# A change to a kernel

A Trainium2 kernel in raw Bass. Each change is traced through the code before it is run; then its result is given, and at the end why.

## The inputs

From the reference program:

~~~python
D_MODEL = 1024
BATCH = 1
SEQ = 512
DEPTH = 2
GRID_W = 64
CTX_LEN = 256
EPS = 1e-6
F_GROUPS = 4
F_GROUP_DIM = D_MODEL // 16
F_WIDTH = F_GROUPS * F_GROUP_DIM
M_HEADS = 4
M_HEAD_DIM = 3 * D_MODEL // 32
M_WIDTH = M_HEADS * M_HEAD_DIM
M_CHUNK = 64
K_CONV = 5
A_HEADS = 4
A_NOPE = 64
A_ROPE = 32
A_V = 3 * D_MODEL // 32
A_WIDTH = A_HEADS * A_V
Q_LORA = D_MODEL // 4
KV_LORA = D_MODEL // 8
Q_BLOCK = 128
ROPE_THETA = 10000.0
MLP_HIDDEN = 4 * D_MODEL
IN_WIDTHS = (F_WIDTH, M_WIDTH, M_WIDTH, M_WIDTH, M_WIDTH, 4 * M_HEADS, Q_LORA, KV_LORA, A_ROPE)
IN_WIDTH = F_WIDTH + 4 * M_WIDTH + 4 * M_HEADS + Q_LORA + KV_LORA + A_ROPE
MIX_WIDTH = F_WIDTH + M_WIDTH + A_WIDTH
HEAD_DIM = 64
A_Q_HEADS = 8
A_KV_HEADS = 2
B_GROUPS = ((128, 1), (512, 4), (2048, 16))
B_HEADS = 4
N_B = len(B_GROUPS)
D_FF = 4 * D_MODEL
A_Q_W = A_Q_HEADS * HEAD_DIM
A_KV_W = A_KV_HEADS * HEAD_DIM
B_W = B_HEADS * HEAD_DIM
IN_W = sum(IN_SIZES)
_drawn_inputs = setup_inputs
def setup_inputs(seed=0):
    out = dict(first_inputs(seed))
    for name, value in second_inputs(seed + 1).items():
        if name != "x":
            out[name + "_2"] = value
    return out
def setup_inputs(seed=0):
    import zlib
    import numpy as np
    out = dict(_drawn_inputs(seed))
    spreads = {}
    factors = {'g_norm1': 8.0,
     'g_norm2': 4.667,
     'g_mlstm': 8.0,
     'g_q_norm': 8.0,
     'g_kv_norm': 8.0,
     'g_final': 3.007,
     'g_mix_2': 4.308,
     'q_norm_a_2': 8.0,
     'k_norm_a_2': 8.0,
     'q_norm_b_2': 8.0,
     'k_norm_b_2': 8.0}
    for name, (base, spread) in spreads.items():
        noise = np.random.default_rng([zlib.crc32(name.encode()), seed]).standard_normal(out[name].shape)
        drawn = base * np.exp(spread * noise) if base else spread * noise
        out[name] = __import__('jax').numpy.asarray(drawn.astype(out[name].dtype))
    for name, factor in factors.items():
        out[name] = (out[name] * factor).astype(out[name].dtype)
    return out
~~~

## The kernel

This version passes the check below. Parts that the changes do not touch are left out, as marked.

~~~python
from contextlib import ExitStack, contextmanager
import concourse.bass as bass
from concourse import mybir
P = 128
D = 1024
KC = D // P
S = 512
C = 256
T_ALL = S + C
NT = S // P
NTC = T_ALL // P
EPS = 1e-6
MH, MD = 4, 96
NOPE, ROPE, AV = 64, 32, 96
# ... lines 15 to 20 left out
PCOLS = 128
NEG = -1e30
PB, PG1, PG2, PGQ, PGKV, PBI, PBF, PCONV, PGM = 0, 48, 56, 64, 66, 67, 68, 69, 109
PQA, PKA, PQB = 64, 65, 66
MODT = 24
MASK_COLS = 2 * 448 + 2 * P
# ... lines 27 to 33 stand in the diff
ACT = mybir.ActivationFunctionType
AX = mybir.AxisListType
class Tally:
# ... lines 37 to 45 left out
    def next(self, key, k=1):
        self.count[key] = self.count.get(key, 0) + k
        return self._value(key)
    def now(self, key, more=0):
        return self._value(key) + more
# ... lines 51 to 70 left out
def program(nc, io, per_pass):
    with ExitStack() as ctx:
# ... lines 73 to 86 left out
        ones = sb("ones", [P, P])
        prm = sb("prm", [P, PCOLS])
        cact = sb("cact", [P, 4, KC, 2])
        mod = sb("mod", [P, 48, 2])
        gain = sb("gain", [P, 2, KC, 2])
        gfin = sb("gfin", [P, KC])
        eps = sb("eps", [P, 1])
        small = sb("small", [P, 80])
        mxg = sb("mxg", [P, 32])
        pp = [ctx.enter_context(nc.psum_tensor(f"pair{i}", [P, PAIR_COLS], F32)) for i in range(4)]
# ... lines 97 to 100 left out
        def area(off, *shape, parts=P):
            n = 1
            for s in shape:
                n *= s
            assert off + n <= ARENA, (off, shape)
            v = arena[0:parts, off:off + n]
            if len(shape) == 2:
                v = v.rearrange("p (a b) -> p a b", b=shape[1])
            if len(shape) == 3:
                v = v.rearrange("p (a b c) -> p a b c", b=shape[1], c=shape[2])
            return v
# ... lines 112 to 114 left out
        tile_used = sem("tile_used")
        job_act = sem("job_for_act")
        job_dve = sem("job_for_dve")
        pair_free = [sem(f"pair_free{i}") for i in range(4)]
# ... lines 119 to 121 left out
        own_dve = sem("own_dve")
# ... lines 123 to 125 left out
        mod_used = sem("mod_used")
        act_dve = sem("act_dve")
        act_pool = sem("act_pool")
        act_pe = sem("act_pe")
        dve_act = sem("dve_act")
        dve_pe = sem("dve_pe")
# ... lines 132 to 141 left out
        sq_free = sem("square_free")
# ... lines 143 to 157 left out
        last_sq = sem("last_square")
# ... lines 159 to 184 left out
        fold_ring = [area(4 * T_ALL + i * S, 2, 256) for i in range(MOD_RING)]
        n_sq = [area(i * T_ALL, T_ALL) for i in range(2)]
# ... lines 187 to 192 stand in the diff
        f_v = area(1536, NTC, 512)
        f_c = area(8 * T_ALL, 2, NT, S)
# ... lines 195 to 275 left out
        gate = [area(i * KC * S, KC, S) for i in range(2)]
# ... lines 277 to 284 left out
        def bank(b):
            return pp[b // 2][:, (b % 2) * S:(b % 2 + 1) * S]
# ... lines 287 to 309 left out
        def dil_mask(n):
            at, k = ((0, 448), (448, 448), (896, P), (896 + P, P))[n]
# ... lines 312 to 316 left out
        def parts_of(n):
            return [(0, S // 2), (S // 2, S)] if n == S else [(0, S), (S, n)]
# ... lines 319 to 324 left out
        def halves(v):
            return v.rearrange("p (a b) -> p a b", b=256)
# ... lines 327 to 350 left out
        def _(sp):
# ... lines 352 to 364 left out
            sp.wait_ge(mod_used, MOD_FIRST + 12)
# ... lines 366 to 370 left out
            sp.wait_ge(mod_used, MOD_FIRST + 15)
# ... lines 372 to 378 left out
            sp.wait_ge(phase, N_PHASES * 4)
# ... lines 380 to 382 left out
        def _(pe):
            t = Tally(pe, "pe", per_pass)
            pe.sem_inc(tile_used, 2)
            pe.sem_inc(mod_used, MOD_FIRST)
# ... lines 387 to 390 left out
            def barrier():
                pe.drain().then_inc(phase, 1)
                pe.wait_ge(phase, t.next(phase, 4))
                pe.sem_inc(phase_seen, 1)
            def take_pair(p):
                pe.wait_ge(pair_free[p], t.next(pair_free[p]))
            def pair_read(p):
                pe.wait_ge(pair_free[p], t.now(pair_free[p], 1))
            def tile():
                slot = t.tile % 2
                t.tile += 1
                pe.wait_ge(w_lo_done, t.next("w_pe") + 2)
                return w_hi[slot], w_lo[slot]
            def passes(w, r):
                return ((w[0], r[0]), (w[0], r[1]), (w[1], r[0]))
            def feature_job(w, kc, rows, c0, m, width, rhs, n, p, signal, k_wait=None):
                take_pair(p)
                for k in range(kc):
                    if k_wait:
                        k_wait(k)
                    for i, (a, b) in enumerate(passes(w, rhs)):
                        for lo, hi in segments(n):
                            mm = pe.matmul(pp[p][0:m, lo:hi], a[0:rows, k * width + c0:k * width + c0 + m],
# ... lines 414 to 427 stand in the diff
                    c, p = q % per, tail_pair(f, q)
                    take_pair(p)
                    for k in range(kc):
                        if q == per and k == kc // 2 and f == 6:
                            sums(n, 0)
                        for i, (x_, y_) in enumerate(passes(w, rhs)):
                            mm = pe.matmul(pp[p][:, 0:b - a], x_[0:rows, k * width + c * P:k * width + (c + 1) * P],
                                           y_[0:rows, k, a:b], start=(k == 0 and i == 0), stop=(k == kc - 1 and i == 2))
                    mm.then_inc(tile_used if q == 2 * per - 1 else job_dve, 1)
# ... lines 437 to 451 stand in the diff
                                mm = pe.matmul(out[:, a:b], x_[:, k * 256 + c * P:k * 256 + (c + 1) * P], y_[:, k, a:b],
                                               start=(k == 0 and i == 0), stop=(k == KC - 1 and i == 2))
                            if k == KC - 1 and b == n:
                                mm.then_inc(signals[c], 1)
            def first_jobs(w, outs, n, signals):
                for k in range(KC):
                    h_wait(k)
                    for c, out in enumerate(outs):
                        for i, (a, b) in enumerate(passes(w, H)):
                            for lo, hi in segments(n):
                                mm = pe.matmul(out[:, lo:hi], a[:, k * 256 + c * P:k * 256 + (c + 1) * P], b[:, k, lo:hi],
                                               start=(k == 0 and i == 0), stop=(k == KC - 1 and i == 2))
                        if k == KC - 1:
                            mm.then_inc(signals[c], 1)
# ... lines 466 to 471 left out
            U, H = (u_hi, u_lo), (h_hi, h_lo)
# ... lines 473 to 486 left out
            def first_mod():
                pe.wait_ge(dve_pe, t.next(dve_pe))
                rows = (pp[0], pp[1], pp[0], pp[2])
                def folded(f):
                    pe.wait_ge(fold_done, f + 1)
                    for c in range(2):
                        for v in range(2):
                            at = S + (MODT - MOD_FOLD + f) * 4 + c * 2 + v
# ... lines 495 to 513 left out
            def turn(g, rows, blocks):
                pe.wait_ge(rows_in, t.next(rows_in))
                for c in range(blocks):
                    at = S + 16 * g + 2 * c
                    mm = pe.transpose(pp[3][:, at:at + 2], rows[:, c * P:(c + 1) * P], ident[0:2, 0:2])
                mm.then_inc(rows_turned, 1)
            def norm(n):
                barrier()
                pe.wait_ge(dve_pe, t.next(dve_pe))
                plain_job(0, [(pp[0][:, a:b], ones[:], n_acc[:, a:b], True, False) for a, b in segments(n)], None)
                pe.wait_ge(last_sq, t.next(last_sq))
                for a, b in segments(n):
                    mm = pe.matmul(pp[0][:, a:b], ones[:], n_sq[1][:, a:b], start=False, stop=True)
                mm.then_inc(job_act, 1)
# ... lines 528 to 561 left out
            def mlp_group(n, layer, i, first_group, last=False):
                def folds():
                    for s in range(MOD_RING):
                        pe.wait_ge(mod_folded, t.next(mod_folded) + MOD_RING)
                        folded_products(MOD_RING, i, s, fold_ring[s], 2 if layer == 0 else 1).then_inc(mod_used, 1)
                for half in range(2):
                    w = tile()
                    if first_group and half == 0:
                        take_pair(0)
                        take_pair(1)
                        halved_first_jobs(w, (pp[0], pp[1]), n, n, (job_act, tile_used))
                        continue
                    for c in range(2):
                        feature_job(w, KC, P, c * P, P, 256, H, n, (2 * half + c) % 3, tile_used if c else job_act)
                for half in range(2):
# ... lines 577 to 588 stand in the diff
                    folds()
            def mlp(n, layer):
# ... lines 591 to 624 left out
            def mlstm(n):
                ctx_q = n > S
                barrier()
# ... lines 628 to 634 left out
                pe.wait_ge(dve_pe, t.next(dve_pe))
# ... lines 636 to 653 left out
                for h in range(MH):
# ... lines 655 to 671 left out
                    for j in range(NTC):
# ... lines 673 to 676 left out
                        for d in range(2):
                            pe.wait_ge(weighted, t.next(weighted))
                            for lo, hi in spans(j, d, ctx_q)[0]:
                                for at in range(lo, hi, P):
                                    i = at // P
                                    col = i * 97 if i < NT else S + (i - NT) * 97
# ... lines 683 to 694 left out
            def mla(n):
# ... lines 696 to 717 left out
                def keys(i, p):
                    at = 2 * MH * P + i * P
                    plain_job(p, [(pp[p][:, a:b], a_hw[:, at:at + P], a_ckv[:, a:b], True, True)
                                  for a, b in segments(T_ALL)], job_act)
                def values(i, p):
                    at = 2 * MH * P + MH * NOPE
# ... lines 724 to 830 left out
            def bank_rope(slot, sq, qg):
# ... lines 832 to 835 left out
                pe.matmul(bank(3), b_perm, qg, start=True, stop=True).then_inc(job_dve, 1)
            def gqa(layer):
# ... lines 838 to 845 left out
                def turned():
# ... lines 847 to 849 left out
                    mm.then_inc(job_act, 1)
                def maxima(j, part=range(NT)):
                    if 0 in part:
                        pe.wait_ge(rope_done, t.next(rope_done) + 2)
                    halves = gqa_halves(j)
# ... lines 855 to 862 left out
                def scores(s):
                    j, c = s // NT, s % NT
                    halves = gqa_halves(j)
# ... lines 866 to 876 left out
                def outputs(s):
# ... lines 878 to 881 left out
                    for kv in range(2):
                        mm = pe.matmul(bank(4 + 2 * (j % 2) + kv), g_va[kv][:, c, :], g_p[s % 3][:, kv, :],
                                       start=(c == 0), stop=(c == NT - 1))
# ... lines 885 to 894 stand in the diff
                bank_rope(0, g_sq[0], g_qg[0])
                w = tile()
                bank_product(w, 0, 256, 0, job_act)
                bank_rope(1, g_sq[1], g_qg[1])
                bank_product(w, P, 256, 1, tile_used)
                bank_rope(0, g_sq[0], g_qg[0])
                t.next(rope_done)
                early, late = range(2), range(2, NT)
# ... lines 903 to 910 left out
                by_feature(w, range(4, KC)).then_inc(tile_used, 1)
# ... lines 912 to 916 left out
                pe.wait_ge(max_done, t.now(max_done, 2))
# ... lines 918 to 930 left out
            def dilated():
# ... lines 932 to 938 left out
                def scores(n, b, by_key):
# ... lines 940 to 945 left out
                    for at, width, c, w in dil_blocks(n):
                        for fixed, window in ((hi[0], hi[1]), (lo[0], hi[1]), (hi[0], lo[1])):
                            for hh in range(2):
                                rows = slice(64 * hh, 64 * hh + 64)
# ... lines 950 to 969 left out
                def shifted(n, b):
# ... lines 971 to 973 left out
                    for at, width, shift in parts:
                        for hh in range(2):
                            rows = slice(64 * hh, 64 * hh + 2)
# ... lines 977 to 1070 left out
            def gates():
# ... lines 1072 to 1077 left out
                pe.wait_ge(dve_pe, t.next(dve_pe))
                for _ in range(4):
                    w = tile()
                    for c in range(2):
# ... lines 1082 to 1088 left out
                        mm.then_inc(tile_used if c else job_dve, 1)
# ... lines 1090 to 1097 left out
            barrier()
            first_mod()
            norm(T_ALL)
            norm_mod()
            for layer in range(2):
                n = T_ALL if layer == 0 else S
                fourier(n)
# ... lines 1105 to 1112 stand in the diff
                gates()
                mlp(S, layer)
            barrier()
        @block.scalar
        def _(act):
# ... lines 1118 to 1121 left out
            def barrier():
                act.drain().then_inc(phase, 1)
                act.wait_ge(phase, t.next(phase, 4))
                act.sem_inc(phase_seen, 1)
            def finish(ins, *signals):
                ins.then_inc(own_act, 1)
                act.wait_ge(own_act, t.next(own_act))
                for s in signals:
                    act.sem_inc(s, 1)
            def split():
# ... lines 1132 to 1134 left out
                act.wait_ge(tile_used, t.next("split"))
                act.activation(w_hi[slot][:], raw[slot][:], ACT.Copy).then_inc(w_hi_done, 1)
            def job(last=False, ahead=0):
                if last:
                    act.wait_ge(tile_used, t.now("split", 1 - ahead))
                else:
                    act.wait_ge(job_act, t.next(job_act))
            def rsqrt_mean(out, psum, width, p, to=act_dve):
                finish(act.activation(out, psum, ACT.Ln, bias=eps[0:out.shape[0], 0:1], scale=1.0 / width),
                       *([pair_free[p]] if p is not None else []))
                act.activation(out, out, ACT.Exp, scale=-0.5).then_inc(to, 1)
# ... lines 1146 to 1151 left out
            def first_mod():
                act.dma_start(prm[:], io["prm"][0]).then_inc(const_in["prm"], 16)
# ... lines 1154 to 1156 left out
                act.activation(cact[:], cvec, ACT.Exp, scale=-1.0).then_inc(act_dve, 1)
# ... lines 1158 to 1160 left out
                def rows(g, p):
                    act.wait_ge(mod_used, MOD_FIRST + 4 * (g + 1))
# ... lines 1163 to 1179 left out
            def late_rows():
                act.wait_ge(mod_used, MOD_FIRST + 18)
# ... lines 1182 to 1184 left out
                finish(act.activation(rows_last, pp[3][0:2, 0:S], ACT.Copy), pair_free[3], rows_in)
            def square(j, n):
# ... lines 1187 to 1197 stand in the diff
                    act.activation(h_hi[:, j, a:b], n_t[j % 4][:, a:b], ACT.Identity,
                                   bias=mod[:, 24 * which + j, s:s + 1]).then_inc(act_dve, 1)
                for part, (a, b) in enumerate(parts_of(n)):
                    s = part if n > S else 0
                    def late_squares(at):
                        if part:
# ... lines 1204 to 1218 stand in the diff
                        high(j, a, b, s)
                        if j:
                            late_squares(j - 1)
            def norm(n, which=None, fresh=False):
                if fresh:
                    for j in range(KC):
                        square(j, n)
                barrier()
                job()
                if which is None:
                    rsqrt_mean(n_r[:, 0:n], pp[0][:, 0:n], D, 0)
                    return
                finish(act.activation(n_r[:, 0:n], pp[0][:, 0:n], ACT.Ln, bias=eps[:, 0:1], scale=1.0 / D), pair_free[0])
                act.activation(n_r[:, 0:n], n_r[:, 0:n], ACT.Exp, scale=-0.5).then_inc(act_dve, 1)
                for j in range(KC):
                    act.wait_ge(dve_act, t.next(dve_act))
                    for s, (a, b) in enumerate(segments(n)):
                        ins = act.activation(h_hi[:, j, a:b], n_t[j % 4][:, a:b], ACT.Identity,
                                             bias=mod[:, 24 * which + j, s:s + 1])
                    ins.then_inc(act_dve, 1)
            def mlp(n, layer):
# ... lines 1240 to 1242 left out
                def group(i, last):
# ... lines 1244 to 1246 left out
                    for half in range(2):
                        split()
                        for c in range(2):
                            job(last=c == 1)
                            act.wait_ge(hid_full, t.next(hid_full))
                            p = (2 * half + c) % 3
                            finish(act.activation(m_r[c][:, 0:n], pp[p][:, 0:n], ACT.Relu), pair_free[p])
                            act.activation(u_hi[:, 2 * half + c, 0:n], m_r[c][:, 0:n], ACT.Square).then_inc(hid_hi, 1)
                    for half in range(2):
                        split()
                        if half:
# ... lines 1258 to 1266 stand in the diff
                        load_ring(0, s)
                group(0, False)
# ... lines 1269 to 1273 left out
            def fourier(n):
# ... lines 1275 to 1278 left out
                for c in range(2):
                    job()
                    act.activation(u_hi[:, c, 0:n], pp[c][:, 0:n], ACT.Copy).then_inc(act_dve, 1)
                split()
            def mlstm(n):
                ctx_q = n > S
                nt = n // P
                barrier()
# ... lines 1287 to 1294 left out
                act.activation(ga, ga, ACT.Ln, bias=ones[0:36, 0:1]).then_inc(act_dve, 1)
# ... lines 1296 to 1304 left out
                act.activation(emc.rearrange("p a b -> p (a b)"), pp[1][:, 0:NTC * 36], ACT.Exp).then_inc(pair_free[1], 1)
                barrier()
# ... lines 1307 to 1312 left out
                def silu(a):
                    lo = 0 if a or ctx_q else 258
                    act.activation(ce[a][:, lo:770], co[a][:, lo:770], ACT.Sigmoid).then_inc(act_dve, 1)
# ... lines 1316 to 1335 left out
                for h in range(MH):
# ... lines 1337 to 1354 left out
                    for j in range(NTC):
# ... lines 1356 to 1360 left out
                        for d in range(2):
                            row = 32 * d + h
                            for src, lo, hi in decay_parts(j, d, ctx_q):
                                ins = act.activation(dec[d][j % 2][:, lo:hi], src[:, lo:hi], ACT.Exp,
                                                     bias=ac[:, j, row:row + 1])
# ... lines 1366 to 1418 left out
                def sums(h):
                    act.wait_ge(mla_used, t.now("mla_base") + NTC * (h + 1) + 3)
                    for i in range(3):
                        ins = act.activation(a_sum[32 * i:32 * i + 32, 0:n], pp[2 + h % 2][96:128, 0:n], ACT.Copy)
                    ins.then_inc(act_dve, 1)
# ... lines 1424 to 1468 left out
            def gqa():
# ... lines 1470 to 1501 left out
                def sums(j):
                    act.wait_ge(st_used, t.now("st_base") + 4 * (j + 1) + 3)
                    act.activation(g_sum[0:64, :], bank(4 + 2 * (j % 2))[64:128, :], ACT.Copy)
                    act.activation(g_sum[64:128, :], bank(5 + 2 * (j % 2))[0:64, :], ACT.Copy).then_inc(act_dve, 1)
# ... lines 1506 to 1521 left out
            def dilated():
# ... lines 1523 to 1548 left out
                def probs(pr, n, b):
# ... lines 1550 to 1552 left out
                    finish(act.activation(d_p[(4 * pr + n) % 3][:, :, 0:k], dil_unit(b)[:, :, 0:k], ACT.Exp,
                                          scale=64 ** -0.5),
                           dl_probs, *((pair_free[2], pair_free[3]) if b else (dl_unit_free,)))
                def sums():
                    act.wait_ge(dl_used, t.next(dl_used, 4) + 3)
                    act.activation(d_sum[0:64], halves(bank(6)[64:128, :]), ACT.Copy)
                    act.activation(d_sum[64:128], halves(bank(7)[0:64, :]), ACT.Copy).then_inc(act_dve, 1)
# ... lines 1560 to 1608 left out
                act.wait_ge(dve_act, t.next(dve_act))
                high(1)
            def gates():
# ... lines 1612 to 1622 left out
                for i in range(4):
                    split()
                    for c in range(2):
                        act.wait_ge(dve_act, t.next(dve_act))
                        act.activation(h_hi[:, 2 * i + c, 0:S], mx_f[2 * c], ACT.Copy).then_inc(act_dve, 1)
# ... lines 1628 to 1635 left out
            act.dma_start(gfin[:], io["gfin"]).then_inc(const_in["start"], 16)
            barrier()
            first_mod()
            split()
            for layer in range(2):
                n = T_ALL if layer == 0 else S
                if layer == 0:
                    norm(T_ALL, 0)
                    late_rows()
                else:
                    halved_norm(T_ALL, 4, 0, early=fourier_constants)
                fourier(n)
                mlstm(n)
# ... lines 1649 to 1660 stand in the diff
                halved_norm(S, 6, 1)
                mlp(S, layer)
            barrier()
        @block.vector
        def _(dve):
            t = Tally(dve, "dve", per_pass)
            dve.sem_inc(w_lo_done, 2)
            dve.sem_inc(sq_free, 2)
# ... lines 1669 to 1676 left out
            def barrier():
                dve.drain().then_inc(phase, 1)
                dve.wait_ge(phase, t.next(phase, 4))
                dve.sem_inc(phase_seen, 1)
            def finish(ins, *signals):
                ins.then_inc(own_dve, 1)
                dve.wait_ge(own_dve, t.next(own_dve))
                for s in signals:
                    dve.sem_inc(s, 1)
# ... lines 1686 to 1692 left out
            def job(last=False):
                if last:
                    dve.wait_ge(tile_used, t.now("split", 1))
                else:
# ... lines 1697 to 1703 stand in the diff
                if not squares:
                    ins.then_inc(pair_free[p], 1)
# ... lines 1706 to 1723 stand in the diff
                for _ in range(tiles):
                    split()
                    for c in range(per_tile):
                        job(last=c == per_tile - 1)
                        residual(j, n, j % 2, 0, squares)
# ... lines 1729 to 1740 left out
            def first_mod():
# ... lines 1742 to 1763 left out
                t.next(mod_used, MOD_EARLY + MOD_NORM)
                dve.wait_ge(const_in["prm"], t.next("prm", 16))
                dve.wait_ge(rows_turned, 3)
                set_half(0, PG1)
            def set_half(which, col):
                at = 24 * which
                finish(dve.tensor_tensor(mod[:, at:at + 24, :],
                                         pp[3][:, S + 48 * which:S + 48 * which + 48].rearrange("p (a b) -> p a b", b=2),
                                         prm[:, PB + at:PB + at + 24].unsqueeze(2).to_broadcast([P, 24, 2]), ALU.add))
                dve.scalar_tensor_tensor(gain[:, which], mod[:, at + 8:at + 16, :], 1.0,
                                         prm[:, col:col + 8].unsqueeze(2).to_broadcast([P, 8, 2]), ALU.add, ALU.mult)
# ... lines 1775 to 1783 stand in the diff
                    job(last=part == 1 and j == KC - 1)
                    finish(dve.scalar_tensor_tensor(x[:, j, a:b], pp[p][:, 0:b - a], mod[:, 16 + 24 * gate + j, s:s + 1],
                                                    x[:, j, a:b], ALU.mult, ALU.add), pair_free[p], x_done)
# ... lines 1787 to 1801 stand in the diff
                    heard()
                    dve.scalar_tensor_tensor(h_lo[:, j, a:b], n_t[j % 4][:, a:b], mod[:, 24 * which + j, s:s + 1],
                                             H32[:, j, a:b], ALU.add, ALU.subtract).then_inc(h_ready, 1)
                def late_residuals(at):
                    for j in range(f, KC):
                        if late[j] == at:
                            part_residual(j, 1)
                            if j == KC - 1:
                                dve.sem_inc(sq_free, 1)
                                if modulated:
                                    set_half(1, PG2)
                def late_adds(at):
                    for j in range(f, KC - 1):
                        if late[j] == at:
                            part_add(j, 1)
# ... lines 1817 to 1823 stand in the diff
                late_residuals(-1)
                late_adds(-1)
# ... lines 1826 to 1832 stand in the diff
                        low(j, part)
                        if j + 2 < KC:
# ... lines 1835 to 1840 left out
            def norm(n, which=None, fresh=False):
                if fresh:
                    for j in range(KC):
                        add_square(j, n)
                barrier()
                heard()
                if which is None:
                    for j in range(KC):
                        finish(dve.scalar_tensor_tensor(x[:, j, 0:n], x[:, j, 0:n], gfin[:, j:j + 1], n_r[:, 0:n],
                                                        ALU.mult, ALU.mult), x_done)
                    return
                def scaled(j):
                    if j >= 4:
                        dve.wait_ge(h_ready, t.now(h_ready) - (KC - j + 3))
                    for s, (a, b) in enumerate(segments(n)):
                        ins = dve.scalar_tensor_tensor(n_t[j % 4][:, a:b], x[:, j, a:b], gain[:, which, j, s:s + 1],
                                                       n_r[:, a:b], ALU.mult, ALU.mult)
                    ins.then_inc(dve_act, 1)
                def low(j):
                    heard()
                    for s, (a, b) in enumerate(segments(n)):
                        ins = dve.scalar_tensor_tensor(h_lo[:, j, a:b], n_t[j % 4][:, a:b],
                                                       mod[:, 24 * which + j, s:s + 1], H32[:, j, a:b],
                                                       ALU.add, ALU.subtract)
                    ins.then_inc(h_ready, 1)
                t.next(h_ready, KC)
                scaled(0)
                scaled(1)
                for j in range(KC):
                    low(j)
                    if j + 2 < KC:
                        scaled(j + 2)
            def mlp(n, layer):
                def ring_fold(s):
                    if layer < 3:
                        dve.wait_ge(mod_used, t.next(mod_used) + MOD_FIRST - MOD_RING)
                        fold(layer + 1, s, mod_ring[s], fold_ring[s], 2 if layer == 0 else 1, mod_folded)
                def group(last):
                    for half in range(2):
                        split()
                        for c in range(2):
# ... lines 1882 to 1885 left out
                            dve.tensor_tensor(u_lo[:, 2 * half + c, 0:n], m_f[c][:, 0:n], U32[:, 2 * half + c, 0:n],
                                              ALU.subtract).then_inc(hid_lo, 1)
                            if last and half == 0 and c:
# ... lines 1889 to 1910 stand in the diff
                    dve.wait_ge(rows_turned, 5)
                    dve.wait_ge(fold_used, MOD_FOLD)
                    set_half(1, PG2)
# ... lines 1914 to 1921 left out
            def mlstm(n):
                ctx_q = n > S
                nt = n // P
                barrier()
# ... lines 1926 to 1947 left out
                ins.then_inc(dve_pe, 1)
# ... lines 1949 to 1951 left out
                barrier()
# ... lines 1953 to 2132 left out
            def bank_rope(tm, qc, root, hi, lo, source, back):
                job()
                finish(dve.tensor_tensor(tm, bank(3), b_sin, ALU.mult), pair_free[3])
                dve.wait_ge(pool_dve, t.next(pool_dve))
                finish(dve.tensor_tensor(tm, tm, qc, ALU.add))
                heard()
# ... lines 2139 to 2145 stand in the diff
                def maxima(j, part=range(NT)):
                    for i in part:
# ... lines 2148 to 2156 left out
                early, late = range(2), range(2, NT)
# ... lines 2158 to 2160 left out
                maxima(1, early)
                rope(4)
                maxima(1, late)
                maxima(2)
                maxima(3)
# ... lines 2166 to 2171 stand in the diff
                    dve.tensor_tensor(y[0:64, :], bank(4 + 2 * (j % 2))[0:64, :], g_sum[0:64, :], ALU.mult)
                    finish(dve.tensor_tensor(y[64:128, :], bank(5 + 2 * (j % 2))[64:128, :], g_sum[64:128, :], ALU.mult),
                           st_free, dve_act)
                    heard()
# ... lines 2176 to 2285 left out
            barrier()
            first_mod()
            split()
            for layer in range(2):
                n = T_ALL if layer == 0 else S
                if layer == 0:
                    norm(T_ALL, 0)
                else:
                    halved_norm(T_ALL, 4, 0, 1, modulated=True)
                fourier(n)
                mlstm(n)
# ... lines 2297 to 2309 stand in the diff
                mlp(S, layer)
            barrier()
        @block.gpsimd
        def _(pool):
# ... lines 2314 to 2316 left out
            def barrier():
                pool.drain().then_inc(phase, 1)
                pool.wait_ge(phase, t.next(phase, 4))
                pool.sem_inc(phase_seen, 1)
            def norm(n):
                barrier()
# ... lines 2323 to 2333 left out
            def mlstm(n):
                ctx_q = n > S
                barrier()
                pool.memset(va[:, :, :, MD:MD + 1], 1.0)
                barrier()
# ... lines 2339 to 2357 left out
            def mla():
                barrier()
# ... lines 2360 to 2366 left out
            def rope_cos(part, qg, qc):
                for i in part:
                    pool.wait_ge(act_pool, t.next(act_pool))
                    pool.wait_ge(rope_done, t.next(rope_done))
                    pool.tensor_tensor(qc[i % 2], qg[i % 2], b_cos, ALU.mult).then_inc(pool_dve, 1)
            pool.memset(ones[:], 1.0)
            pool.memset(eps[:], EPS)
            barrier()
            for layer in range(2):
                n = T_ALL if layer == 0 else S
                if layer == 0:
                    norm(T_ALL)
# ... lines 2379 to 2388 stand in the diff
                rope_cos(range(5), g_qg, g_qc)
                pool.wait_ge(const_in["dilated"], t.next("dilated", 16))
# ... lines 2391 to 2395 left out
            barrier()
# ... lines 2397 to 2476 left out
def _constants():
# ... lines 2478 to 2496 left out
    row, col = np.arange(S) // 64, np.arange(S) % 64
# ... lines 2498 to 2515 left out
        for half in range(2):
# ... lines 2517 to 2526 left out
def _pack(a):
# ... lines 2528 to 2536 left out
    prm = np.zeros((4, P, PCOLS), f4)
# ... lines 2538 to 2573 left out
    out.update(prm=prm, cv=np.ascontiguousarray(cv.transpose(1, 0, 2, 3).reshape(P, -1)), modw=modw, headw=headw)
    return out
_OUT = (P, KC, S)
def build(nc, arrays, per_pass):
    io = {k: nc.dram_tensor(f"in_{k}_dram", v.shape, F32, kind="ExternalInput").ap() for k, v in arrays.items()}
    io["rows"] = nc.dram_tensor("negm_rows_dram", (36, T_ALL), F32, kind="Internal").ap()
    io["out"] = nc.dram_tensor("out_dram", _OUT, F32, kind="ExternalOutput").ap()
# ... lines 2581 to 2593 left out
~~~

## The check

Each version is built for the chip and then run in the instruction-level simulator with its race detector on. The run must end, and the outputs must be finite and agree with the reference within bounds. A version can fail by a data race, a semaphore race, a deadlock, NaN or inf, wrong values, a read of memory that it has not written, or a refusal by the build. The simulator fills memory that was never written with NaN and refuses most reads of bytes that still belong to an earlier tile.

## Change 1, to the kernel above

~~~diff
--- before.py
+++ after.py
@@ -27,7 +27,7 @@
 MOD_FIRST, MOD_RING = 6, 3
 MOD_EARLY, MOD_NORM, MOD_FOLD = 14, 4, 6
 ARENA = 15360
-N_PHASES = 1 + 4 + 3 + 2 + 1
+N_PHASES = 1 + 4 + 3 + 1
 F32 = mybir.dt.float32
 F32R = mybir.dt.float32r
 ALU = mybir.AluOpType
@@ -187,6 +187,9 @@
         n_acc = area(2 * T_ALL, T_ALL)
         n_r = area(3 * T_ALL, T_ALL)
         n_t = [area((4 + i) * T_ALL, T_ALL) for i in range(4)]
+        n_acc2 = area(8 * T_ALL, S)
+        n_sq2 = [area((9 + i) * T_ALL, S) for i in range(2)]
+        n_sum2 = area(11 * T_ALL, S)
         m_r = [area((8 + i) * T_ALL, T_ALL) for i in range(2)]
         m_f = [area((10 + i) * T_ALL, T_ALL) for i in range(2)]
         f_pf = area(0, 2, T_ALL)
@@ -414,14 +417,19 @@
                                            b[0:rows, k, lo:hi], start=(k == 0 and i == 0),
                                            stop=(k == kc - 1 and i == 2))
                 mm.then_inc(signal, 1)
-            def sums(n, part):
+            def sums(n, part, double=False):
                 a, b = parts_of(n)[part]
                 pe.wait_ge(dve_pe, t.next(dve_pe))
                 take_pair(3)
+                if double:
+                    pe.matmul(pp[3][:, b - a:2 * (b - a)], ones[:], n_acc2[:, a:b], start=True, stop=False)
+                    pe.wait_ge(last_sq, t.next(last_sq))
+                    pe.matmul(pp[3][:, b - a:2 * (b - a)], ones[:], n_sq2[1][:, a:b], start=False, stop=True)
                 pe.matmul(pp[3][:, 0:b - a], ones[:], n_acc[:, a:b], start=True, stop=False)
-                pe.wait_ge(last_sq, t.next(last_sq))
+                if not double:
+                    pe.wait_ge(last_sq, t.next(last_sq))
                 pe.matmul(pp[3][:, 0:b - a], ones[:], n_sq[1][:, a:b], start=False, stop=True).then_inc(job_act, 1)
-            def tail_jobs(w, f, kc, rows, width, rhs, n, folds=None):
+            def tail_jobs(w, f, kc, rows, width, rhs, n, folds=None, double=False):
                 per = KC - f
                 for q in range(2 * per):
                     a, b = parts_of(n)[q // per]
@@ -437,15 +445,15 @@
                     if q == 1 and folds:
                         folds()
                     if q == per and f == 4:
-                        sums(n, 0)
-            def halved_first_jobs(w, outs, n, norm_n, signals):
+                        sums(n, 0, double)
+            def halved_first_jobs(w, outs, n, norm_n, signals, double=False):
                 for part, (a, b) in enumerate(parts_of(norm_n)):
                     if a >= n:
                         t.next(h_ready, KC)
                         continue
                     for k in range(KC):
                         if part == 0 and k == 6:
-                            sums(norm_n, 1)
+                            sums(norm_n, 1, double)
                         h_wait(k)
                         for c, out in enumerate(outs):
                             for i, (x_, y_) in enumerate(passes(w, H)):
@@ -577,12 +585,10 @@
                     w = tile()
                     if half == 0:
                         first_down(w, n)
-                    elif last and layer in (0, 2):
-                        tail_jobs(w, 4, 4, P, 512, U, n, folds)
+                    elif last and layer < 3:
+                        tail_jobs(w, 4, 4, P, 512, U, n, folds, layer == 1)
                         return
                     for c in range(2 if half == 0 else 0, 4):
-                        if half and last and c == 2 and layer < 3:
-                            folds()
                         feature_job(w, 4, P, c * P, P, 512, U, n, (4 * half + c + 1) % 3,
                                     tile_used if c == 3 else job_dve)
                 if layer < 3 and not last:
@@ -885,10 +891,7 @@
                     mm.then_inc(st_used, 1)
                 take_pair(0)
                 take_pair(1)
-                if layer == 3:
-                    halved_first_jobs(tile(), (bank(0), bank(1)), S, S, (job_act, tile_used))
-                else:
-                    first_jobs(tile(), (bank(0), bank(1)), S, (job_act, tile_used))
+                halved_first_jobs(tile(), (bank(0), bank(1)), S, S, (job_act, tile_used), layer == 2)
                 for p in range(2, 4):
                     pair_read(p)
                 pe.wait_ge(const_in["gqa"], t.next("gqa", 16))
@@ -1105,8 +1108,6 @@
                 mlstm(n)
                 mla(n)
                 mlp(n, layer)
-            norm(S)
-            norm(S)
             for layer in range(2, 4):
                 gqa(layer)
                 dilated()
@@ -1187,11 +1188,14 @@
                 act.wait_ge(x_done, t.next(x_done))
                 act.wait_ge(sq_free, t.next(sq_free))
                 act.activation(n_sq[j % 2][:, 0:n], x[:, j, 0:n], ACT.Square).then_inc(act_dve if j < KC - 1 else last_sq, 1)
-            def part_square(j, e, a, b):
+            def part_square(j, e, a, b, double=False):
                 act.wait_ge(x_done, t.next(x_done))
                 act.wait_ge(sq_free, t.next(sq_free))
-                act.activation(n_sq[e % 2][:, a:b], x[:, j, a:b], ACT.Square).then_inc(act_dve if j < KC - 1 else last_sq, 1)
-            def halved_norm(n, f, which, early=None):
+                ins = act.activation(n_sq[e % 2][:, a:b], x[:, j, a:b], ACT.Square)
+                if double:
+                    ins = act.activation(n_sq2[e % 2][:, a:b], x[:, j, a:b], ACT.Square, scale=gfin[:, j:j + 1])
+                ins.then_inc(act_dve if j < KC - 1 else last_sq, 1)
+            def halved_norm(n, f, which, early=None, double=False):
                 late = late_at(f)
                 def high(j, a, b, s):
                     act.wait_ge(dve_act, t.next(dve_act))
@@ -1204,15 +1208,24 @@
                             return
                         for j in range(f, KC):
                             if late[j] == at:
-                                part_square(j, j + KC - f, *parts_of(n)[1])
+                                part_square(j, j + KC - f, *parts_of(n)[1], double)
                     if part == 0:
                         for j in range(f, KC):
-                            part_square(j, j, a, b)
+                            part_square(j, j, a, b, double)
                     late_squares(-1)
                     job()
-                    finish(act.activation(n_r[:, a:b], pp[3][:, 0:b - a], ACT.Ln, bias=eps[:, 0:1], scale=1.0 / D),
-                           pair_free[3])
-                    act.activation(n_r[:, a:b], n_r[:, a:b], ACT.Exp, scale=-0.5).then_inc(act_dve, 1)
+                    if double:
+                        r1 = x[:, part, S:T_ALL]
+                        finish(act.activation(r1, pp[3][:, 0:b - a], ACT.Ln, bias=eps[:, 0:1], scale=1.0 / D))
+                        finish(act.activation(r1, r1, ACT.Exp, scale=-0.5))
+                        act.activation(n_r[:, a:b], r1, ACT.Square).then_inc(act_dve, 1)
+                        act.wait_ge(dve_act, t.next(dve_act))
+                        finish(act.activation(n_sum2[:, a:b], n_sum2[:, a:b], ACT.Ln, bias=eps[:, 0:1], scale=1.0 / D))
+                        act.activation(n_sum2[:, a:b], n_sum2[:, a:b], ACT.Exp, scale=-0.5).then_inc(act_dve, 1)
+                    else:
+                        finish(act.activation(n_r[:, a:b], pp[3][:, 0:b - a], ACT.Ln, bias=eps[:, 0:1], scale=1.0 / D),
+                               pair_free[3])
+                        act.activation(n_r[:, a:b], n_r[:, a:b], ACT.Exp, scale=-0.5).then_inc(act_dve, 1)
                     if part == 0 and early:
                         early()
                     for j in range(KC):
@@ -1258,9 +1271,9 @@
                             load(0)
                             load(1)
                             load(2)
-                        if last and layer < 3 and (half == 0 or layer == 1):
+                        if last and layer < 3 and half == 0:
                             for c in range(4):
-                                square(4 * half + c, n)
+                                part_square(c, c, 0, n, layer == 1)
                 if layer < 3:
                     act.dma_start(prm[:], io["prm"][layer + 1]).then_inc(const_in["prm"], 16)
                     for s in range(MOD_RING):
@@ -1649,12 +1662,8 @@
                 mla(n, layer)
                 halved_norm(n, 4, 1)
                 mlp(n, layer)
-            norm(S)
             for layer in range(2, 4):
-                if layer == 2:
-                    norm(S, 0, fresh=True)
-                else:
-                    halved_norm(S, 4, 0)
+                halved_norm(S, 4, 0, double=layer == 2)
                 gqa()
                 dilated()
                 gates()
@@ -1697,7 +1706,7 @@
                     dve.wait_ge(job_dve, t.next(job_dve))
             def heard(k=1):
                 dve.wait_ge(act_dve, t.next(act_dve, k))
-            def residual(j, n, p, which, squares=False):
+            def residual(j, n, p, which, squares=False, double=False):
                 for s, (a, b) in enumerate(segments(n)):
                     ins = dve.scalar_tensor_tensor(x[:, j, a:b], pp[p][:, a:b], mod[:, 16 + 24 * which + j, s:s + 1],
                                                    x[:, j, a:b], ALU.mult, ALU.add)
@@ -1706,18 +1715,22 @@
                     return
                 finish(ins, pair_free[p], x_done)
                 if j:
-                    add_square(j - 1, n)
+                    add_square(j - 1, n, double)
                 if j == KC - 1:
                     add_square(j, n)
-            def add_square(j, n):
+            def add_square(j, n, double=False):
                 if j == KC - 1:
                     dve.sem_inc(sq_free, 1)
                     return
                 heard()
                 if j == 0:
                     ins = dve.tensor_copy(n_acc[:, 0:n], n_sq[0][:, 0:n])
+                    if double:
+                        ins = dve.tensor_copy(n_acc2[:, 0:n], n_sq2[0][:, 0:n])
                 else:
                     ins = dve.tensor_tensor(n_acc[:, 0:n], n_acc[:, 0:n], n_sq[j % 2][:, 0:n], ALU.add)
+                    if double:
+                        ins = dve.tensor_tensor(n_acc2[:, 0:n], n_acc2[:, 0:n], n_sq2[j % 2][:, 0:n], ALU.add)
                 finish(ins, sq_free, *([dve_pe] if j == KC - 2 else []))
             def out_proj(n, tiles, per_tile, squares=False):
                 j = 0
@@ -1775,9 +1788,10 @@
             def set_first_half():
                 dve.wait_ge(const_in["prm"], t.next("prm", 16))
                 set_half(0, PG1)
-            def halved_norm(n, f, which, gate, modulated=False):
+            def halved_norm(n, f, which, gate, modulated=False, double=False):
                 late = late_at(f)
                 first = t.now(h_ready)
+                r = n_sum2 if double else n_r
                 def part_residual(j, part):
                     a, b = parts_of(n)[part]
                     s, p = part if n > S else 0, tail_pair(f, part * (KC - f) + j - f)
@@ -1787,15 +1801,25 @@
                 def part_add(j, part):
                     a, b = parts_of(n)[part]
                     heard()
-                    finish(dve.tensor_tensor(n_acc[:, a:b], n_acc[:, a:b], n_sq[(j + part * (KC - f)) % 2][:, a:b], ALU.add),
-                           sq_free, *([dve_pe] if j == KC - 2 else []))
+                    e = (j + part * (KC - f)) % 2
+                    ins = dve.tensor_tensor(n_acc[:, a:b], n_acc[:, a:b], n_sq[e][:, a:b], ALU.add)
+                    if double:
+                        ins = dve.tensor_tensor(n_acc2[:, a:b], n_acc2[:, a:b], n_sq2[e][:, a:b], ALU.add)
+                    finish(ins, sq_free, *([dve_pe] if j == KC - 2 else []))
                 def scaled(j, part):
                     a, b = parts_of(n)[part]
                     s = part if n > S else 0
                     if j >= 4:
                         dve.wait_ge(h_ready, first + KC * part + j - 3)
                     dve.scalar_tensor_tensor(n_t[j % 4][:, a:b], x[:, j, a:b], gain[:, which, j, s:s + 1],
-                                             n_r[:, a:b], ALU.mult, ALU.mult).then_inc(dve_act, 1)
+                                             r[:, a:b], ALU.mult, ALU.mult).then_inc(dve_act, 1)
+                def both_roots(part):
+                    a, b = parts_of(n)[part]
+                    heard()
+                    finish(dve.tensor_tensor(n_sum2[:, a:b], pp[3][:, b - a:2 * (b - a)], n_r[:, a:b], ALU.mult),
+                           pair_free[3], dve_act)
+                    heard()
+                    finish(dve.tensor_tensor(n_sum2[:, a:b], n_sum2[:, a:b], x[:, part, S:T_ALL], ALU.mult))
                 def low(j, part):
                     a, b = parts_of(n)[part]
                     s = part if n > S else 0
@@ -1817,7 +1841,7 @@
                 for j in range(f, KC):
                     part_residual(j, 0)
                     if j == f:
-                        add_square(f - 1, n)
+                        add_square(f - 1, n, double)
                     else:
                         part_add(j - 1, 0)
                 dve.sem_inc(sq_free, 1)
@@ -1826,7 +1850,10 @@
                 if modulated:
                     dve.wait_ge(mod_used, t.now(mod_used) + MOD_FIRST)
                 for part in range(2):
-                    heard()
+                    if double:
+                        both_roots(part)
+                    else:
+                        heard()
                     scaled(0, part)
                     scaled(1, part)
                     for j in range(KC):
@@ -1889,22 +1916,23 @@
                                 ring_fold(0)
                     for half in range(2):
                         split()
-                        if half and last and layer in (0, 2):
+                        if half and last and layer < 3:
                             return
                         for c in range(4):
                             job(last=c == 3)
-                            residual(4 * half + c, n, (4 * half + c + 1) % 3, 1, last and layer < 3)
+                            residual(4 * half + c, n, (4 * half + c + 1) % 3, 1, last and layer < 3, layer == 1)
                             if c == 1 and (half == 0 or not last):
                                 ring_fold(2 if last else 1 + half)
                                 if last and layer < 3:
                                     set_first_half()
+                                if last and layer == 1:
+                                    dve.wait_ge(own_dve, t.now(own_dve))
+                                    finish(dve.tensor_tensor(gain[:, 0], gain[:, 0],
+                                                             gfin[:].unsqueeze(2).to_broadcast([P, KC, 2]), ALU.mult))
                 group(False)
                 with t.loop(HID // GRP - 2, f"mlp{layer}"):
                     group(False)
                 group(True)
-                if layer == 1:
-                    dve.wait_ge(mod_used, t.now(mod_used) + MOD_FIRST)
-                    set_half(1, PG2)
             def fourier(n):
                 split()
                 if n > S:
@@ -2139,7 +2167,7 @@
                 finish(dve.tensor_tensor(tm, tm, root, ALU.mult))
                 finish(dve.tensor_copy(hi, source))
                 finish(dve.tensor_tensor(lo, source, back, ALU.subtract), rope_done)
-            def gqa():
+            def gqa(layer):
                 def rope(i):
                     hi, lo = (g_kh, g_kl) if i == 0 else (g_qh[:, i - 1, :], g_ql[:, i - 1, :])
                     bank_rope(g_tm, g_qc[i % 2], g_r[i % 2], hi, lo, g_tm, hi.bitcast(F32))
@@ -2166,6 +2194,10 @@
                 for j in range(4):
                     if j == 3:
                         split()
+                    if layer == 2:
+                        for c in (2 * j, 2 * j + 1):
+                            finish(dve.scalar_tensor_tensor(halves(x[:, c, 0:S]), halves(x[:, c, 0:S]), gfin[:, c:c + 1],
+                                                            x[:, 0:2, S:T_ALL], ALU.mult, ALU.mult))
                     heard()
                     finish(dve.reciprocal(g_sum, g_sum))
                     y = g_y[j % 2]
@@ -2297,13 +2329,9 @@
                 mla(n)
                 halved_norm(n, 4, 1, 0)
                 mlp(n, layer)
-            norm(S)
             for layer in range(2, 4):
-                if layer == 2:
-                    norm(S, 0, fresh=True)
-                else:
-                    halved_norm(S, 4, 0, 1, modulated=True)
-                gqa()
+                halved_norm(S, 4, 0, 1, modulated=True, double=layer == 2)
+                gqa(layer)
                 dilated()
                 gates()
                 halved_norm(S, 6, 1, 0)
@@ -2379,10 +2407,7 @@
                 mlstm(n)
                 mla()
                 mlp(n, layer)
-            barrier()
             for layer in range(2, 4):
-                if layer == 2:
-                    norm(S)
                 pool.wait_ge(const_in["gqa"], t.next("gqa", 16))
                 pool.memset(g_va[0][:, :, 64:128], 1.0)
                 pool.memset(g_va[1][:, :, 0:64], 1.0)
~~~

### Trace

1. The hunks in order:
- `N_PHASES` goes from 11 to 9.
- New arena areas: `n_acc2` at 6144, `n_sq2` at 6912 and 7680, `n_sum2` at 8448, each 512 wide.
- PE `sums` gains a second product in `pp[3][:, 256:512]`. `tail_jobs` and `halved_first_jobs` pass `double` on.
- PE `mlp` layer 1 now uses `tail_jobs`. `gqa` always uses `halved_first_jobs`. Two `norm(S)` calls go.
- ACT: `part_square` also writes `n_sq2`; `halved_norm` computes r1 in `x[:, part, S:T_ALL]`, r1² in `n_r` and r2 in `n_sum2`; `mlp` squares change.
- DVE: `residual` and `add_square` take `double`, and `part_add` uses that of `halved_norm`; `both_roots` is new; `mlp` layer 1 multiplies `gain[:, 0]` by `gfin`; the tail `set_half(1, PG2)` is removed; `gqa` rescales x.
- Pool: one `barrier()` and one `norm(S)` go.

2. Phases. PE loses two `norm(S)`, each with one `barrier()`. ACT loses `norm(S)` and `norm(S, 0, fresh=True)`, and DVE the same. Pool loses `barrier()` and `norm(S)`. That is two barriers on each of four engines, and 11 - 2 = 9, so `sp.wait_ge(phase, N_PHASES * 4)` agrees.

3. Algebra. The first norm gives x·g·r1. Its mean square is r1²·mean(g²x²). `part_square` with `scale=gfin[:, j:j + 1]` gives (g·x)². `both_roots` forms sum2·r1², ACT takes (·/D + eps)^-0.5 = r2, and DVE multiplies by r1. `scaled` then uses x·(gain·gfin)·(r1·r2), which is right provided that `gain[:, 0]` holds the product. The later residual base needs x·g·r1, and `gqa` writes it: `halves(x[:, c, 0:S])` is [P,2,256], matching `x[:, 0:2, S:T_ALL]`. The four trips j = 0..3 cover c = 0..7.

4. PSUM in `sums`. With n = S the parts are (0,256) and (256,512), so b - a = 256. Columns 256:512 and 0:256 are both in bank 6. Could the second `start=True` destroy the first sum? The Trainium skill's PSUM page says `first_mm` clears bits of the whole bank, not data. The first group has both its matmuls before the second group starts, so no later accumulate depends on its bits. Closed by the order `n_acc2`, `n_sq2[1]`, `n_acc`, `n_sq[1]`. Folded products sit at columns from S upwards, in bank 7.

5. Readers of bank 6. ACT reads 0:256 through `finish(... Ln ...)`, then its `act_dve` increment lets DVE's first `heard()` pass. DVE reads 256:512 and only then signals `pair_free[3]`. PE's next `take_pair(3)` waits on that. The double branch of ACT does not signal `pair_free[3]`, so there is one release per take. No collision.

6. The handshake per part. ACT: `act_dve` (n_r), waits `dve_act`, `act_dve` (n_sum2). DVE: `heard`, `dve_act`, `heard`, multiply under `finish`. Two increments meet two waits; the single `dve_act` meets ACT's `t.next(dve_act)`. ACT's Ln and Exp chains are each separated by `finish`. No cycle appears.

7. Squares for layer 1. In half 0 of the last group, c = 0..3: DVE `residual` signals `x_done`, ACT squares into `n_sq[c % 2]` and `n_sq2[c % 2]`, and signals once on the second. `add_square` for j = 0..2 runs in `residual`. `add_square(3)` comes at `j == f`, and `part_add` does 4..6. At j = 6 `dve_pe` rises; `last_sq` comes from j = 7. This is the count that layers 0 and 2 use.

8. Overlap. `n_acc2` and `n_sq2[0]` lie on `m_r` (6144 to 7679), `n_sq2[1]` and `n_sum2` on `m_f` (7680 to 9215). The first write waits `x_done` after the first down residual. DVE issues that residual after its `u_lo` work of the same group, and `finish` waits for it. ACT's own reads of `m_r` come before that `u_lo` work through `hid_hi`, which the Square that reads `m_r` raises. Closed for `mlp`. Whether `gqa` areas overlap `n_sum2` early cannot be told, since those area lines are left out.

9. Removed `set_half(1, PG2)`. `halved_norm(..., modulated=True)` calls it in `late_residuals` when j == KC - 1, after the wait on `mod_used`, unless that residual is at -1; `late_at` is left out. The call still occurs once, after the last gate-1 residual. ACT's read of `gfin` relies on the load counted in `const_in["start"]`, whose wait is among left-out lines.

10. The gain product. At half 0, c = 1 of the last group of layer 1, DVE runs `ring_fold(2)`, `set_first_half()`, then
`dve.wait_ge(own_dve, t.now(own_dve))`
`finish(dve.tensor_tensor(gain[:, 0], gain[:, 0], gfin...))`.
What does that wait cover? `set_half(0, PG1)` is two instructions. The first, into `mod`, is in `finish`: `own_dve` rises from v - 1 to v and DVE waits for v. The second is `dve.scalar_tensor_tensor(gain[:, which], ..., ALU.add, ALU.mult)`, whose line ends there, with no `then_inc`. The next line is `def set_first_half():`, so nothing follows it in the body.

11. `Tally.now` returns the value already counted, without an added step: `pair_read` has to ask for `t.now(pair_free[p], 1)` to wait for a further increment. So the new wait is for v, which was met before the `gain` write was issued. It holds nothing back and says nothing about the `gain` write.

12. The reader is the very next engine instruction, and it reads all 16 elements per partition of `gain[:, 0]` that the previous one writes. Could the Vector queue's order cover it? The Trainium skill's VectorE page says that the DRAIN does not make a same-engine read-after-write safe without a semaphore; a semaphore or an intervening DVE op removes the stale read. A wait is no DVE op. Neither is present. Elsewhere the kernel puts `finish` between dependent DVE operations, as inside `set_half` for `mod`. Before this change, `gain` was read only in `scaled`, after many later `finish` waits, so the missing increment did no harm.

13. x rescale in `gqa`. Each write is under `finish`, and DVE's last reads of old x, `scaled` for all eight j, were issued earlier by the same engine with `finish` between. r1 in `x[:, 0:2, S:T_ALL]` is read there, not written. No fault found.

14. Weighing. Banks, handshakes, phase counts and algebra hold on the printed lines. The read of `gain[:, 0]` right after its unsignalled write is unordered on every schedule, since the wait placed there is already satisfied. A race detector that follows semaphores should report it in the last group of layer 1's MLP, before any output is compared. The forecast is a data race on `gain`; the remaining doubt is whether the detector counts this same-engine pair.

Verdict before the run: it fails with a data race (chance of passing: 17 in 100).

### Result

The version failed with a data race.

~~~text
RaceCondition: Single-core race (core 0)
READ(gain) without proper synchronization with prior op WRITE(gain) which is DVE instruction #1802, but this READ is only synchronized with DVE instructions through #1801.
Prior Instruction I-20511 : DVE TensorScalarPtr wait:S[own_dve]>=838 out=[dt.float32@gain_set:[[32, 128], [1, 16]]] in=[dt.float32@mod_set+16:[[96, 128], [1, 16]], 1, dt.float32@prm_set+48:[[128, 128], [1, 8], [0, 2]]] op0=AluOpType.add reverse0=False op1=AluOpType.mult reverse1=False apply_transpose=False is_tensor_scalar_addr=False is_scalar_tensor_tensor=True is_tensor_tensor_scan=False negate_second_output=False 
Current Instruction I-20513 : DVE TensorTensor wait:S[own_dve]>=838 out=[dt.float32@gain_set:[[32, 128], [1, 16]]] in=[dt.float32@gain_set:[[32, 128], [1, 16]], dt.float32@gfin_set:[[8, 128], [1, 8], [0, 2]]] op=AluOpType.mult  update:S[own_dve]++1
~~~

## Trying a fix

Steps 10 to 12 found this fault: write #1802 (I-20511) is the unsignalled `gain` write in `set_half`; read I-20513 is the product with `gfin`. Both wait for `own_dve` 838, covering only #1801. The patch gives that write its own increment and wait; `finish` supplies both.

~~~diff
--- before.py
+++ after.py
@@ -1784,6 +1784,6 @@
                                          pp[3][:, S + 48 * which:S + 48 * which + 48].rearrange("p (a b) -> p a b", b=2),
                                          prm[:, PB + at:PB + at + 24].unsqueeze(2).to_broadcast([P, 24, 2]), ALU.add))
-                dve.scalar_tensor_tensor(gain[:, which], mod[:, at + 8:at + 16, :], 1.0,
-                                         prm[:, col:col + 8].unsqueeze(2).to_broadcast([P, 8, 2]), ALU.add, ALU.mult)
+                finish(dve.scalar_tensor_tensor(gain[:, which], mod[:, at + 8:at + 16, :], 1.0,
+                                                prm[:, col:col + 8].unsqueeze(2).to_broadcast([P, 8, 2]), ALU.add, ALU.mult))
             def set_first_half():
                 dve.wait_ge(const_in["prm"], t.next("prm", 16))
@@ -1927,5 +1927,4 @@
                                     set_first_half()
                                 if last and layer == 1:
-                                    dve.wait_ge(own_dve, t.now(own_dve))
                                     finish(dve.tensor_tensor(gain[:, 0], gain[:, 0],
                                                              gfin[:].unsqueeze(2).to_broadcast([P, KC, 2]), ALU.mult))
~~~

The `gain` write now raises `own_dve`, and DVE waits for that value before the product reads it. `finish` counts its own increment through `t.next`, so every call of `set_half` stays balanced, and no other engine's signal changes. The remaining risk is a second fault that this race hid: arena overlap in `gqa` after the removed barriers, or ACT's new read of `gfin`. Both rest partly on left-out lines. Chance of passing: 68 in 100.

The patched version passed the check.

The pass confirms that the product now reads `gain` after a counted write; the patched version was not run on a chip. The patch cures the fault and keeps the whole of the change. Every call of `set_half` now waits for its last write, though only the call before the new product is shown to need it. The dropped wait was not tested alone, but it asked for a value already met. No other place to mend shows.

## Why change 1 failed

The rule that decides is in the Trainium skill's VectorE page: the DRAIN does not make a same-engine read-after-write safe. Before the change, the first norm came to its read of `gain` through the `dve.drain()` of `barrier`, and the halved norms came to it after later `finish` waits. That page measured stale reads on trn2 for other pairs, so a chip may be exposed too; this pair itself was not run there.

The trace in hindsight. One reason in step 12 is too broad: it says that every earlier read of `gain` came after many later `finish` waits, while the first norm's read, after `first_mod()` and `split()`, is shown ordered by the drain in `barrier`. The verdict does not rest on it. Steps 10 to 12 decided it. The message also settles the doubt left in step 14, whether the detector counts a same-engine pair. Step 8 left the `gqa` area overlap open and step 9 left `late_at` and the `gfin` wait open, all on left-out lines; the pass of the patched version, which keeps those parts, shows that they do not fail the check. The trace named no second fault, and the run showed none.

To carry over. When a change adds a Vector read right after a helper's last write, check that something between the two covers the write: a wait for its own increment or for that of a later Vector compute instruction, directly or through another engine that has waited for it, or a drain as in `barrier`. A wait for the count already reached, such as `t.now(own_dve)`, orders nothing issued after that count.
